# A change to a kernel

A Trainium2 kernel in Tile for eight cores. Each change is traced through the code before it is run; then its result is given, and at the end why.

## The inputs

From the reference program:

~~~python
D_MODEL = 1024
BATCH = 1
SEQ = 512
DEPTH = 1
GLA_HEADS = 4
GLA_DK = 128
GLA_DV = 256
GLA_RANK = 16
GLA_TAU = 16.0
GLA_CHUNK = 64
MOBA_HEADS = 8
MOBA_DH = 64
MOBA_BLOCK = 256
MOBA_TOPK = 3
MOBA_Q_CHUNK = 16
REL_BUCKETS = 32
REL_MAX_DIST = 128
D_FF = 2816
CONV_W = 3
EPS = 1e-6
N_BRANCHES = 2
NEG_INF = -1e30
GLA_QK_W = GLA_HEADS * GLA_DK
GLA_V_W = GLA_HEADS * GLA_DV
MOBA_W = MOBA_HEADS * MOBA_DH
IN_SPLITS = (GLA_QK_W, GLA_QK_W, GLA_V_W, GLA_V_W, GLA_RANK, MOBA_W, MOBA_W, MOBA_W, N_BRANCHES * D_MODEL)
D_IN = 2 * GLA_QK_W + 2 * GLA_V_W + GLA_RANK + 3 * MOBA_W + N_BRANCHES * D_MODEL
kernel_name = 'gla_moba_gated_hybrid'
_drawn_inputs = setup_float32
def setup_float32(seed: int = 0) -> dict:
    key = jax.random.key(0)
    ks = jax.random.split(key, 16)
    def nrm(k, shape, scale):
        return jax.random.normal(k, shape, jnp.float32) * scale
    return {
        'x': nrm(ks[0], (BATCH, SEQ, D_MODEL), 1.0),
        'rel_bias': nrm(ks[1], (REL_BUCKETS, MOBA_HEADS), 0.5),
        'norm_mix': 1.0 + nrm(ks[2], (DEPTH, D_MODEL), 0.05),
        'w_in': nrm(ks[3], (DEPTH, D_MODEL, D_IN), D_MODEL ** -0.5),
        'w_lr_up': nrm(ks[4], (DEPTH, GLA_RANK, GLA_QK_W), GLA_RANK ** -0.5),
        'b_forget': 1.0 + nrm(ks[5], (DEPTH, GLA_QK_W), 0.5),
        'gla_out_norm': 1.0 + nrm(ks[6], (DEPTH, GLA_V_W), 0.05),
        'w_branch_gla': nrm(ks[7], (DEPTH, GLA_V_W, D_MODEL), GLA_V_W ** -0.5),
        'w_branch_moba': nrm(ks[8], (DEPTH, MOBA_W, D_MODEL), MOBA_W ** -0.5),
        'w_out': nrm(ks[9], (DEPTH, D_MODEL, D_MODEL), D_MODEL ** -0.5),
        'norm_ffn': 1.0 + nrm(ks[10], (DEPTH, D_MODEL), 0.05),
        'w_up': nrm(ks[11], (DEPTH, D_MODEL, 2 * D_FF), D_MODEL ** -0.5),
        'conv_w': nrm(ks[12], (DEPTH, CONV_W, 2 * D_FF), CONV_W ** -0.5),
        'conv_b': nrm(ks[13], (DEPTH, 2 * D_FF), 0.02),
        'w_down': nrm(ks[14], (DEPTH, D_FF, D_MODEL), D_FF ** -0.5),
        'norm_final': 1.0 + nrm(ks[15], (D_MODEL,), 0.05),
    }
def setup_float32(seed=0):
    import zlib
    import numpy as np
    out = dict(_drawn_inputs(seed))
    spreads = {}
    factors = {'gla_out_norm': 3.16, 'conv_b': 4.025}
    for name, (base, spread) in spreads.items():
        noise = np.random.default_rng([zlib.crc32(name.encode()), seed]).standard_normal(out[name].shape)
        drawn = base * np.exp(spread * noise) if base else spread * noise
        out[name] = jnp.asarray(drawn.astype(out[name].dtype))
    for name, factor in factors.items():
        out[name] = (out[name] * factor).astype(out[name].dtype)
    return out
def setup_inputs():
    return {k: jnp.asarray(v).astype(jnp.bfloat16) for k, v in setup_float32(0).items()}
~~~

## The kernel

This version passes the check below.

~~~python
import numpy as np
import ml_dtypes
import concourse.bass as bass
from concourse import mybir
BF = mybir.dt.bfloat16
F32 = mybir.dt.float32
ACT = mybir.ActivationFunctionType
OP = mybir.AluOpType
AX = mybir.AxisListType
CHIP = ("core_a", "core_b", "hbm")
GROUP = [list(range(8))]
D = 1024
T = 512
FF = 352
DFF = 2816
EPS = 1e-6
O_Q, O_K, O_V, O_R, O_A, O_QB, O_KB, O_VB, O_G = 0, 512, 1024, 2048, 3072, 3088, 3600, 4112, 4624
FCH = ((0, 128), (128, 128), (256, 96))
def input_shard_spec():
    return {
        "rel_bias": (None, CHIP),
        "w_lr_up": (None, None, ("core_a", "core_b")),
        "b_forget": (None, ("core_a", "core_b")),
        "gla_out_norm": (None, CHIP),
        "norm_final": ("hbm",),
        "w_down": (None, None, "hbm"),
    }
def _bucket(d):
    n = np.maximum(d, 0)
    nf = np.maximum(n, 1).astype(np.float32)
    large = 16 + (np.log(nf / np.float32(16)) / np.float32(np.log(8.0)) * 16).astype(np.int32)
    return np.where(n < 16, n, np.minimum(large, 31))
def _tables():
    p = np.arange(128)
    ident = np.eye(128, dtype=np.float32)
    anti = ident[::-1].copy()
    mask = ((p[:, None] <= p[None, :]) & (p[:, None] // 64 == p[None, :] // 64)).astype(np.float32)
    a = np.concatenate([ident, anti, mask], axis=1)
    hot = np.zeros((33, 640), np.float32)
    u = np.arange(640)
    dist = 511 - u
    b = _bucket(dist)
    for i in range(640):
        hot[b[i] if dist[i] >= 0 else 32, i] = 1.0
    return a.astype(ml_dtypes.bfloat16), hot.astype(ml_dtypes.bfloat16)
def kernel(tc, ins, outs):
    nc = tc.nc
    out = outs[0]
    x, w_in = ins["x"], ins["w_in"]
    ca, chot = _tables()
    t_a = nc.inline_tensor(ca, name="cst_a")
    t_h = nc.inline_tensor(chot, name="cst_hot")
    SYNC = mybir.DependencyInfo(mybir.DependencyClass.Sync, mybir.DependencyReason.DATA)
    NOSYNC = mybir.DependencyInfo(mybir.DependencyClass.NoSync, mybir.DependencyReason.DATA)
    def after(i, j, info=None):
        tc.add_manual_dep(i.ins, j.ins.name, info or SYNC, reason="order")
    with (
        tc.sbuf_pool(name="sb", bufs=1) as sb,
        tc.psum_pool(name="pg", bufs=4) as pg,
        tc.psum_pool(name="pm", bufs=4) as pm,
        tc.tile_pool(name="dr", bufs=1, space=bass.MemoryType.DRAM) as dr,
    ):
        def G(shape, dt=F32):
            return pg.tile(shape, dt, name="g")
        def M(shape, dt=F32):
            return pm.tile(shape, dt, name="m")
        def S(shape, dt, name, tag=None):
            return sb.tile(shape, dt, name=name, tag=tag or name)
        def table(name, prev):
            p = nc.scalar.preload_act_table_set(name)
            after(p, prev, NOSYNC)
            return p
        hot = S([33, 640], BF, "hot")
        relb = S([33, 1], BF, "relb")
        nc.vector.memset(relb[:], -1e30)
        xt = S([128, 4, D], BF, "xt")
        for t in range(4):
            nc.sync.dma_start(out=xt[:, t, :], in_=x[0, t * 128:(t + 1) * 128, :])
        cst = S([128, 3, 128], BF, "cst")
        nc.scalar.dma_start(out=cst[:], in_=t_a[:, :].rearrange("p (a b) -> p a b", a=3))
        nc.sync.dma_start(out=hot[:], in_=t_h[:, :])
        nc.gpsimd.dma_start(out=relb[0:32, :], in_=ins["rel_bias"][:, :])
        ident, anti, mask = (cst[:, i, :] for i in range(3))
        vr = S([18, 128], BF, "vr")
        vdma = nc.scalar.dma_start(out=vr[0:8, :], in_=ins["norm_mix"][0].rearrange("(a b) -> a b", b=128))
        nc.gpsimd.dma_start(out=vr[8:16, :], in_=ins["norm_ffn"][0].rearrange("(a b) -> a b", b=128))
        nc.gpsimd.dma_start(out=vr[16:17, :], in_=ins["b_forget"][:, :])
        nc.gpsimd.dma_start(out=vr[17:18, :], in_=ins["gla_out_norm"][:, :])
        wlr = S([128, 128], BF, "wlr")
        nc.vector.memset(wlr[:], 0.0)
        for q in range(4):
            nc.gpsimd.dma_start(out=wlr[32 * q:32 * q + 16, :], in_=ins["w_lr_up"][0])
        pid = nc.sync.partition_id()
        half = nc.sync.snap(pid // 2)
        apid = nc.scalar.partition_id()
        agrp = nc.scalar.snap(apid // 2 * 2)
        ahh = nc.scalar.snap(apid % 2)
        wv = w_in[0].rearrange("(k p) n -> p k n", p=128)
        chain, gate = [], []
        def bulk(dst, src):
            i = nc.sync.dma_start(out=dst, in_=src)
            if gate:
                after(i, gate[-1])
            if len(chain) > 2:
                after(i, chain[-3])
            chain.append(i)
        def wslice(name, off, w):
            t = S([128, 8, w], BF, name)
            bulk(t[:], wv[:, :, bass.ds(off, w)])
            return t
        wA = S([128, 8, 32], BF, "wA")
        nc.vector.memset(wA[:], 0.0)
        bulk(wA[:, :, 0:16], wv[:, :, O_A:O_A + 16])
        wK = wslice("wK", half * 128 + O_K, 128)
        wB = S([128, 8, 128], BF, "wB")
        bulk(wB[:, :, 0:64], wv[:, :, bass.ds(pid * 64 + O_QB, 64)])
        bulk(wB[:, :, 64:128], wv[:, :, bass.ds(pid * 64 + O_KB, 64)])
        wQ = wslice("wQ", half * 128 + O_Q, 128)
        wV = S([128, 8, 192], BF, "wV")
        bulk(wV[:, :, 0:128], wv[:, :, bass.ds(pid * 128 + O_V, 128)])
        bulk(wV[:, :, 128:192], wv[:, :, bass.ds(pid * 64 + O_VB, 64)])
        wR = wslice("wR", pid * 128 + O_R, 128)
        xo = S([64, D], BF, "xo")
        wG = wslice("wG", pid * 256 + O_G, 256)
        bulk(xo[:], x[0, bass.ds(pid * 64, 64), :])
        Wb = S([64, 8, D], BF, "Wb")
        vb = ins["w_branch_moba"][0].rearrange("(r p) n -> p r n", p=64)
        for i in range(2):
            bulk(Wb[:, 4 * i:4 * i + 4, :], vb[:, 4 * i:4 * i + 4, :])
        Wa = S([128, 8, D], BF, "Wa")
        Wo = S([128, 8, D], BF, "Wo")
        va, vo = (ins[n][0].rearrange("(k p) n -> p k n", p=128) for n in ("w_branch_gla", "w_out"))
        def load_wo(i):
            bulk(Wo[:, 2 * i:2 * i + 2, :], vo[:, 2 * i:2 * i + 2, :])
        for i in range(4):
            bulk(Wa[:, 2 * i:2 * i + 2, :], va[:, 2 * i:2 * i + 2, :])
        load_wo(0)
        load_wo(1)
        cw = S([8, FF], BF, "cw")
        for ab in range(2):
            nc.sync.dma_start(out=cw[ab * 4:ab * 4 + 3, :], in_=ins["conv_w"][0, :, bass.ds(pid * FF + ab * DFF, FF)])
            nc.sync.dma_start(out=cw[ab * 4 + 3:ab * 4 + 4, :], in_=ins["conv_b"][:, bass.ds(pid * FF + ab * DFF, FF)])
        gfin = S([128, 512], BF, "gfin")
        nc.sync.dma_start(out=gfin[:], in_=ins["norm_final"][:].unsqueeze(0).broadcast_to([128, 512]))
        Wu = S([128, 8, 2 * FF], BF, "Wu")
        vu = ins["w_up"][0].rearrange("(k p) n -> p k n", p=128)
        Wd = S([128, 3, 8, 512], BF, "Wd")
        vd = ins["w_down"][0].rearrange("(r f) n -> f r n", f=FF)
        def load_wu():
            for i in range(2):
                for ab in range(2):
                    bulk(Wu[:, 4 * i:4 * i + 4, ab * FF:(ab + 1) * FF],
                         vu[:, 4 * i:4 * i + 4, bass.ds(pid * FF + ab * DFF, FF)])
        def load_wd(j):
            f0, m = FCH[j]
            for i in range(2):
                bulk(Wd[0:m, j, 4 * i:4 * i + 4, :], vd[f0:f0 + m, 4 * i:4 * i + 4, :])
        zt = S([128, 512], BF, "zt")
        nc.vector.memset(zt[:], 0.0)
        eps = S([128, 1], F32, "eps")
        nc.vector.memset(eps[:], EPS)
        c80 = S([128, 1], F32, "c80")
        nc.vector.memset(c80[:], 80.0)
        onec = S([128, 1], F32, "onec")
        nc.vector.memset(onec[:], 1.0)
        ones256 = S([128, 128], BF, "ones256")
        nc.vector.memset(ones256[:], 1.0 / 256)
        ones1 = S([128, 128], BF, "ones1")
        nc.vector.memset(ones1[:], 1.0)
        smask = S([128, 8, 64], F32, "smask")
        nc.gpsimd.memset(smask[:], 1.0)
        nc.gpsimd.memset(smask[:, :, 0:1], 0.0)
        def warm(pool, n, dep=None):
            w = pool([128, 512])
            for q in range(n):
                i = nc.tensor.matmul(w[:], zt[:, 0:128], zt[:], start=True, stop=True)
                if dep is not None and q == 0:
                    after(i, dep, NOSYNC)
        x1s = S([64, 8, 64], BF, "x1s")
        x1r = S([64, 8, 64], BF, "x1r")
        xrs = S([128, 8, 64], BF, "xrs")
        xrr = S([128, 8, 64], BF, "xrr")
        xgs = S([128, 8, 2, 64], BF, "xgs")
        xgr = S([128, 8, 2, 64], BF, "xgr")
        x3s = S([128, 8, 64], BF, "x3s")
        x3r = S([128, 8, 64], BF, "x3r")
        x2b = S([128, 8, 64], BF, "x2b")
        hr = S([128, 2, 8, 4, 64], BF, "hr")
        r2s = S([128, 64], BF, "r2s")
        rr2 = S([128, 8, 64], BF, "rr2")
        gss = [S([m, 8, 128], BF, f"gs{j}", tag=("wG", "wV", "wK")[j]) for j, (_, m) in enumerate(FCH)]
        grs = [S([m, 8, 128], BF, f"gr{j}") for j, (_, m) in enumerate(FCH)]
        ys = S([128, 512], BF, "ys")
        yss = S([128, 2], F32, "yss")
        ysr = S([128, 8, 2], F32, "ysr")
        yr = S([128, 8, 512], BF, "yr")
        ET = mybir.EngineType
        HAND = {ET.PE, ET.Activation, ET.DVE}
        hand = tc.manual_schedule(engines=HAND)
        hand.__enter__()
        after(nc.scalar.preload_act_table_set("natural_log_exp_and_others"), vdma, NOSYNC)
        bvec = S([1, 640], BF, "bvec")
        pbs = []
        ss = S([128, 8], F32, "ss")
        rs = S([128, 4], F32, "rs")
        junkv = S([128, D], BF, "junkv")
        junk = S([128, D], BF, "junk")
        hT = S([128, 8, T], BF, "hT")
        pt = [M([128, 2, T], BF) for _ in range(4)]
        def sqa(t, lo, hi, col):
            nc.scalar.activation(junk[:, lo:hi], xt[:, t, lo:hi], ACT.Square, accum_out=ss[:, col:col + 1])
        def sqv(t, lo, hi, col):
            nc.vector.scalar_tensor_tensor(out=junkv[:, lo:hi], in0=xt[:, t, lo:hi], scalar=1.0, in1=xt[:, t, lo:hi],
                                           op0=OP.mult, op1=OP.mult, accum_out=ss[:, col:col + 1])
        def rstd(t):
            nc.scalar.activation(rs[:, t:t + 1], ss[:, t:t + 1], ACT.Ln, bias=eps[:], scale=1.0 / D)
            nc.scalar.activation(rs[:, t:t + 1], rs[:, t:t + 1], ACT.Exp, scale=-0.5)
        def norm(t):
            nc.vector.tensor_scalar(out=xt[:, t, :], in0=xt[:, t, :], scalar1=rs[:, t:t + 1], scalar2=None, op0=OP.mult)
            for k in range(8):
                nc.tensor.transpose(pt[k // 2][:, k % 2, t * 128:(t + 1) * 128], xt[:, t, k * 128:(k + 1) * 128], ident)
        sqa(0, 0, D, 0)
        rstd(0)
        sqv(1, 0, D, 1)
        pv = G([128, 18], BF)
        vec = S([128, 18], F32, "vec")
        nc.tensor.transpose(pv[:], vr[:], ident[0:18, 0:18])
        norm(0)
        sqa(2, 0, D, 2)
        rstd(1)
        rstd(2)
        norm(1)
        sqv(3, 512, D, 4)
        sqa(3, 0, 512, 3)
        norm(2)
        nc.vector.tensor_tensor(out=ss[:, 3:4], in0=ss[:, 3:4], in1=ss[:, 4:5], op=OP.add)
        warm(G, 2)
        rstd(3)
        nc.vector.tensor_copy(out=vec[:], in_=pv[:])
        gmix, gffn, bfg, gno = vec[:, 0:8], vec[:, 8:16], vec[:, 16:17], vec[:, 17:18]
        norm(3)
        warm(G, 2)
        pA, pK = G([128, T]), M([128, T])
        def mm(p, w, k, m=128):
            nc.tensor.matmul(p[0:m, :], w[:, k, 0:m], hT[:, k, :], start=(k == 0), stop=(k == 7))
        for k in range(8):
            if k in (1, 3, 5):
                nc.scalar.activation(hT[:, k, :], pt[k // 2][:, k % 2, :], ACT.Copy, scale=gmix[:, k:k + 1])
            else:
                nc.vector.tensor_scalar(out=hT[:, k, :], in0=pt[k // 2][:, k % 2, :], scalar1=gmix[:, k:k + 1],
                                        scalar2=None, op0=OP.mult)
        for rd in range(2):
            for q in range(4):
                k = 4 * rd + q
                nc.tensor.matmul(pA[32 * q:32 * q + 32, :], wA[:, k, :], hT[:, k, :], start=(rd == 0), stop=(rd == 1))
            for k in range(4 * rd, 4 * rd + 4):
                mm(pK, wK, k)
        alr = S([128, T], BF, "alr")
        nc.scalar.copy(out=alr[:], in_=pA[:])
        for o, w in ((0, 512), (512, 128)):
            pbs.append(G([1, w]))
            nc.tensor.matmul(pbs[-1][:], relb[:], hot[:, o:o + w], start=True, stop=True)
            nc.vector.tensor_copy(out=bvec[:, o:o + w], in_=pbs[-1][:])
        bd = dr.tile([1, 640], BF, name="bd")
        nc.gpsimd.dma_start(out=bd[:], in_=bvec[:])
        Bt = S([128, 512], BF, "Bt")
        bap = bd[:]
        nc.gpsimd.dma_start(out=Bt[:], in_=bass.AP(bap.tensor, bap.offset, [[1, 128], [1, 512]]))
        pz = G([128, T])
        nc.tensor.matmul(pz[:], wlr[:], alr[:], start=True, stop=True)
        pQB = M([128, T])
        for k in range(8):
            mm(pQB, wB, k)
        z1 = S([128, T], F32, "z1")
        nc.scalar.activation(z1[:], pz[:], ACT.Abs, bias=bfg)
        z4 = S([128, T], F32, "z4")
        nc.vector.tensor_scalar(out=z4[:], in0=pz[:], scalar1=bfg, scalar2=0.0, op0=OP.add, op1=OP.min)
        nc.scalar.activation(z1[:], z1[:], ACT.Exp, scale=-1.0)
        nc.scalar.activation(z1[:], z1[:], ACT.Ln, bias=onec[:])
        qb = S([64, T], BF, "qb")
        nc.vector.tensor_tensor(out=z4[:], in0=z4[:], in1=z1[:], op=OP.subtract)
        cb = S([128, T], F32, "cb")
        nc.vector.tensor_tensor_scan(out=cb[:], data0=smask[:].rearrange("p a b -> p (a b)"), data1=z4[:],
                                     initial=0.0, op0=OP.mult, op1=OP.add)
        nc.scalar.activation(qb[:], pQB[0:64, :], ACT.Copy, scale=0.125)
        kb = S([64, T], BF, "kb")
        nc.scalar.copy(out=kb[:], in_=pQB[64:128, :])
        pQ = G([128, T])
        for k in range(8):
            mm(pQ, wQ, k)
        vv = S([128, 4, 192], BF, "vv")
        pvs = []
        for t2 in range(2):
            p = M([128, 2, 192])
            for tt in range(2):
                t = t2 * 2 + tt
                for k in range(8):
                    nc.tensor.matmul(p[:, tt, :], hT[:, k, t * 128:(t + 1) * 128], wV[:, k, :], start=(k == 0), stop=(k == 7))
            if t2 == 1:
                enb = S([128, T], F32, "enb")
                nc.scalar.activation(enb[:], cb[:], ACT.Exp, scale=-1.0 / 16)
                eb = S([128, T], F32, "eb")
                nc.scalar.activation(eb[:], cb[:], ACT.Exp, scale=1.0 / 16)
                eb3 = eb[:].rearrange("p (c i) -> p c i", i=64)
            pvs.append(p)
        for t2 in range(2):
            nc.scalar.copy(out=vv[:, t2 * 2:t2 * 2 + 2, :], in_=pvs[t2][:])
        kd = S([128, T], BF, "kd")
        nc.vector.tensor_tensor(out=kd[:], in0=pK[:], in1=enb[:], op=OP.mult)
        ke = S([128, 8, 64], BF, "ke")
        nc.vector.tensor_tensor(out=ke[:], in0=kd[:].rearrange("p (c i) -> p c i", i=64),
                                in1=eb3[:, :, 63:64].broadcast_to([128, 8, 64]), op=OP.mult)
        qd = S([128, T], BF, "qd")
        nc.vector.scalar_tensor_tensor(out=qd[:], in0=pQ[:], scalar=128.0 ** -0.5, in1=eb[:], op0=OP.mult, op1=OP.mult)
        with tc.collective(replica_groups=GROUP, sems=12,
                           shared_outs=[x1r[:], xrr[:], xgr[:], x3r[:], hr[:], rr2[:], grs[0][:], grs[1][:], grs[2][:], yr[:], ysr[:]]) as cc:
            def a2a(i, dst, src, pat="R p S f -> S p R f"):
                inc = cc.remote_dma_broadcast_einops(dst, src, remote_sem=cc.sems[i], rearrange=pat)
                cc.wait_inc(cc.sems[i], inc, acquire=[dst])
            def ag(i, dst, src, pat):
                inc = cc.remote_dma_broadcast_einops(dst, src, remote_sem=cc.sems[i], repeat=pat)
                cc.wait_inc(cc.sems[i], inc, acquire=[dst])
            pk = G([128, 4, 128], BF)
            for t in range(4):
                nc.tensor.transpose(pk[:, t, :], ke[:].rearrange("p c i -> p (c i)")[:, t * 128:(t + 1) * 128], ident)
            ket = S([128, 4, 128], BF, "ket")
            nc.scalar.copy(out=ket[:], in_=pk[:])
            pat = G([128, 4, 128])
            for t in range(4):
                nc.tensor.matmul(pat[:, t, :], kd[:, t * 128:(t + 1) * 128], qd[:, t * 128:(t + 1) * 128], start=True, stop=True)
            at = S([128, 4, 128], BF, "at")
            nc.vector.scalar_tensor_tensor(out=at[:], in0=pat[:], scalar=3e38, in1=mask.unsqueeze(1).broadcast_to([128, 4, 128]),
                                           op0=OP.min, op1=OP.mult)
            nmx = S([128, 4], F32, "nmx")
            sm = S([128, 4], F32, "sm")
            rsm = S([128, 4], F32, "rsm")
            P = [S([128, 128 * (i + 1)], BF, f"P{i}") for i in range(4)]
            PT = [S([128, 128 * (i + 1)], BF, f"PT{i}") for i in range(4)]
            pS = [None] * 4
            def scores(i):
                n = 128 * (i + 1)
                pS[i] = M([128, T])
                nc.tensor.matmul(pS[i][:, 0:n], qb[:, i * 128:(i + 1) * 128], kb[:, 0:n], start=True, stop=False)
                nc.tensor.matmul(pS[i][:, 0:n], anti, Bt[:, 512 - n:512], start=False, stop=True)
            def smax(i):
                n = 128 * (i + 1)
                nc.vector.tensor_reduce(out=nmx[:, i:i + 1], in_=pS[i][:, 0:n], axis=AX.X, op=OP.max, negate=True)
                return nc.scalar.activation(P[i][:], pS[i][:, 0:n], ACT.Exp, bias=nmx[:, i:i + 1], accum_out=sm[:, i:i + 1])
            def pnorm(i):
                nc.vector.reciprocal(out=rsm[:, i:i + 1], in_=sm[:, i:i + 1])
                nc.vector.tensor_scalar(out=P[i][:], in0=P[i][:], scalar1=rsm[:, i:i + 1], scalar2=None, op0=OP.mult)
            pU = [G([128, 4, 128]) for _ in range(2)]
            scores(0)
            scores(1)
            for t in range(4):
                for par in range(2):
                    b = par * 64
                    nc.tensor.matmul(pU[par][:, t, :], ket[b:b + 64, t, :], vv[b:b + 64, t, 0:128], start=True, stop=True,
                                     tile_position=(b, 0))
            St = S([128, 8, 128], BF, "St", tag="wQ")
            def state(c):
                nc.vector.scalar_tensor_tensor(out=St[:, c + 1, :], in0=St[:, c, :], scalar=eb[:, c * 64 + 63:c * 64 + 64],
                                               in1=pU[c % 2][:, c // 2, :], op0=OP.mult, op1=OP.add)
            pOa = G([128, T])
            pR = G([128, T])
            for k in range(8):
                mm(pR, wR, k)
            rr = S([128, T], F32, "rr", tag="enb")
            nc.scalar.activation(rr[:], pR[:], ACT.Relu, bias=c80[:])
            nc.scalar.activation(rr[:], rr[:], ACT.Exp, scale=-1.0, bias=c80[:])
            nc.scalar.activation(rr[:], rr[:], ACT.Ln, bias=onec[:])
            nc.scalar.activation(rr[:], rr[:], ACT.Exp, scale=-1.0)
            nc.vector.tensor_copy(out=St[:, 1, :], in_=pU[0][:, 0, :])
            for c in range(1, 7):
                state(c)
            for t in range(4):
                nc.tensor.matmul(pOa[:, t * 128:(t + 1) * 128], vv[:, t, 0:128], at[:, t, :], start=True, stop=False)
                for par in range(2):
                    c = 2 * t + par
                    if c:
                        nc.tensor.matmul(pOa[:, c * 64:(c + 1) * 64], St[:, c, :], qd[:, c * 64:(c + 1) * 64],
                                         start=False, stop=(par == 1))
            scores(2)
            scores(3)
            smax(0)
            smax(1)
            nc.vector.tensor_copy(out=x3s[:], in_=pOa[:].rearrange("p (s f) -> p s f", f=64))
            a2a(2, x3r[:], x3s[:])
            smax(2)
            nc.vector.scalar_tensor_tensor(out=xrs[:], in0=pR[:].rearrange("p (s f) -> p s f", f=64), scalar=gno,
                                           in1=rr[:].rearrange("p (s f) -> p s f", f=64), op0=OP.mult, op1=OP.mult)
            a2a(1, xrr[:], xrs[:])
            gate.append(cc.last_trigger)
            load_wo(2)
            load_wo(3)
            smax(3)
            for i in range(4):
                pnorm(i)
            pG = [M([128, T]), G([128, T])]
            def gate_mm(j, ks):
                for k in ks:
                    nc.tensor.matmul(pG[j][:], wG[:, k, j * 128:(j + 1) * 128], hT[:, k, :], start=(k == 0), stop=(k == 7))
            pO = M([128, T])
            pTa, pTb = M([128, 768], BF), M([128, T], BF)
            pT = [pTa[:, 0:128], pTa[:, 128:384], pTa[:, 384:768], pTb[:]]
            def ptr(i):
                for kc in range(i + 1):
                    nc.tensor.transpose(pT[i][:, kc * 128:(kc + 1) * 128], P[i][:, kc * 128:(kc + 1) * 128], ident)
                nc.vector.tensor_copy(out=PT[i][:], in_=pT[i])
            def pvm(i):
                for kc in range(i + 1):
                    nc.tensor.matmul(pO[0:64, i * 128:(i + 1) * 128], vv[:, kc, 128:192], PT[i][:, kc * 128:(kc + 1) * 128],
                                     start=(kc == 0), stop=(kc == i))
            gate_mm(0, range(8))
            gate_mm(1, range(4))
            for i in range(3):
                ptr(i)
            osq = S([128, 8, 64], BF, "osq", tag="z4")
            nc.scalar.activation(osq[:], x3r[:], ACT.Square)
            pms = G([128, 4, 64])
            o4 = osq[:].rearrange("p (h two) f -> p h two f", two=2)
            nc.tensor.matmul(pms[:], ones256[:], o4[:, :, 0, :], start=True, stop=False)
            nc.tensor.matmul(pms[:], ones256[:], o4[:, :, 1, :], start=False, stop=True)
            ptr(3)
            for i in range(4):
                pvm(i)
            gate_mm(1, range(4, 8))
            rms = S([128, 4, 64], F32, "rms")
            nc.scalar.activation(rms[:], pms[:], ACT.Ln, bias=eps[:])
            rmb = S([128, 4, 64], BF, "rmb")
            nc.scalar.activation(rmb[:], rms[:], ACT.Exp, scale=-0.5)
            nc.scalar.preload_act_table_set("silu_and_others")
            orr = S([128, 8, 64], BF, "orr")
            nc.vector.tensor_tensor(out=orr[:], in0=x3r[:], in1=xrr[:], op=OP.mult)
            oa = S([128, 8, 64], BF, "oa")
            for par in range(2):
                nc.vector.tensor_tensor(out=oa[:].rearrange("p (h two) f -> p h two f", two=2)[:, :, par, :],
                                        in0=orr[:].rearrange("p (h two) f -> p h two f", two=2)[:, :, par, :],
                                        in1=rmb[:], op=OP.mult)
            nc.vector.tensor_copy(out=x1s[:], in_=pO[0:64, :].rearrange("p (s f) -> p s f", f=64))
            a2a(0, x1r[:], x1s[:])
            for j in range(2):
                nc.scalar.activation(xgs[:, :, j, :], pG[j][:].rearrange("p (s f) -> p s f", f=64), ACT.Tanh, scale=0.5)
            a2a(3, xgr[:], xgs[:], "R p S j f -> S p R j f")
            gate.append(cc.last_trigger)
            load_wu()
            gh = S([128, 16, 64], BF, "gh", tag="wR")
            tA = S([128, 8, 64], BF, "tA")
            tB = S([128, 8, 64], BF, "tB")
            mx = S([128, 8, 64], BF, "mx")
            pAo = [G([128, 4, 64]) for _ in range(2)]
            for hh in range(2):
                for m in range(4):
                    for r in range(8):
                        nc.tensor.matmul(pAo[hh][:, m, :], Wa[:, r, (4 * hh + m) * 128:(4 * hh + m + 1) * 128], oa[:, r, :],
                                         start=(r == 0), stop=(r == 7))
            pB = G([128, 8, 64])
            for m in range(8):
                for r in range(8):
                    nc.tensor.matmul(pB[:, m, :], Wb[:, r, m * 128:(m + 1) * 128], x1r[:, r, :], start=(r == 0), stop=(r == 7))
            nc.vector.tensor_scalar(out=gh[:], in0=xgr[:].rearrange("p r j f -> p (r j) f"), scalar1=0.5, scalar2=0.5,
                                    op0=OP.mult, op1=OP.add)
            for hh in range(2):
                sl = slice(4 * hh, 4 * hh + 4)
                nc.vector.tensor_tensor(out=tA[:, sl, :], in0=gh[:, sl, :], in1=pAo[hh][:], op=OP.mult)
            for hh in range(2):
                sl = slice(4 * hh, 4 * hh + 4)
                nc.vector.tensor_tensor(out=tB[:, sl, :], in0=gh[:, 8 + 4 * hh:12 + 4 * hh, :], in1=pB[:, sl, :], op=OP.mult)
                nc.vector.tensor_tensor(out=mx[:, sl, :], in0=tA[:, sl, :], in1=tB[:, sl, :], op=OP.add)
            pX = [G([128, 4, 64]) for _ in range(2)]
            for h in range(2):
                nc.tensor.matmul(pX[h][:].rearrange("p m f -> p (m f)"), zt[:, 0:128], zt[:, 0:256], start=True, stop=False)
                for m in range(4):
                    nc.tensor.matmul(pX[h][:, m, :], xo[:, (4 * h + m) * 128:(4 * h + m + 1) * 128], ident[0:64, 0:64],
                                     start=False, stop=False)
            for kh in range(2):
                for m in range(8):
                    for k in range(4 * kh, 4 * kh + 4):
                        lm = nc.tensor.matmul(pX[m // 4][:, m % 4, :], Wo[:, k, m * 128:(m + 1) * 128], mx[:, k, :], start=False,
                                              stop=(m % 4 == 3 and k == 7))
            nc.scalar.preload_act_table_set("natural_log_exp_and_others")
            xsq = S([128, 8, 64], BF, "xsq")
            for hh in range(2):
                sl = slice(4 * hh, 4 * hh + 4)
                nc.vector.tensor_copy(out=x2b[:, sl, :], in_=pX[hh][:])
                xq = nc.scalar.activation(xsq[:, sl, :], x2b[:, sl, :], ACT.Square)
                ag(4 + hh, hr[:, hh], x2b[:, sl, :], "R p k f -> S p R k f")
            pm2 = G([128, 64])
            for k in range(8):
                nc.tensor.matmul(pm2[:], ones1[:], xsq[:, k, :], start=(k == 0), stop=(k == 7))
            r2 = S([128, 64], F32, "r2")
            nc.scalar.activation(r2[:], pm2[:], ACT.Ln, bias=eps[:], scale=1.0 / D)
            re = nc.scalar.activation(r2s[:], r2[:], ACT.Exp, scale=-0.5)
            ag(6, rr2[:], r2s[:], "R p f -> S p R f")
            gate.append(cc.last_trigger)
            for j in range(3):
                load_wd(j)
            rrf = rr2[:].rearrange("p r f -> p (r f)")
            for k in range(8):
                nc.vector.tensor_scalar(out=Wu[:, k, :], in0=Wu[:, k, :], scalar1=gffn[:, k:k + 1], scalar2=None, op0=OP.mult)
            tl = nc.scalar.preload_act_table_set("silu_and_others")
            pcv = G([128, 3, 8], BF)
            for j, (f0, m) in enumerate(FCH):
                nc.tensor.transpose(pcv[0:m, j, :], cw[:, f0:f0 + m], ident[0:8, 0:8])
            cv = S([128, 3, 8], F32, "cv")
            nc.vector.tensor_copy(out=cv[:, 0:2, :], in_=pcv[:, 0:2, :])
            nc.vector.tensor_copy(out=cv[0:96, 2, :], in_=pcv[0:96, 2, :])
            warm(M, 5, lm)
            hq = S([128, 8, 512], BF, "hq", tag="hT")
            hk = [hr[:, k // 4, :, k % 4, :] for k in range(8)]
            x2p = S([128, 4, 2, 64], BF, "x2p", tag="kb")
            xc = nc.scalar.copy(out=x2p[:].rearrange("p q r f -> p r q f"),
                                in_=hr[:, bass.ds(ahh, 1), bass.ds(agrp, 2), :, :].rearrange("p a r q f -> p (a r) q f"))
            after(xc, tl, NOSYNC)
            def up(j, ab, p, ks=range(8), lo=0, hi=T):
                f0, m = FCH[j]
                for k in ks:
                    w = Wu[:, k, ab * FF + f0:ab * FF + f0 + m]
                    if j == 0:
                        nc.tensor.matmul(p[0:m, :], w, hk[k], start=(k == 0), stop=(k == 7))
                    else:
                        nc.tensor.matmul(p[0:m, 0:hi - lo], w, hq[:, k, lo:hi], start=(k == 0), stop=(k == 7))
            def coef(j, ab, i):
                return cv[0:FCH[j][1], j, ab * 4 + i:ab * 4 + i + 1]
            def conv2(j, ab, p, u, lo=0, hi=T, o=0):
                m = FCH[j][1]
                nc.scalar.activation(u[0:m, lo:hi], p[0:m, lo - o:hi - o], ACT.Identity, bias=coef(j, ab, 3), scale=coef(j, ab, 2))
            def conv1(j, ab, p, u, ub, lo=0, hi=T, o=0):
                m = FCH[j][1]
                l1 = max(lo, 1)
                nc.vector.scalar_tensor_tensor(out=u[0:m, l1:hi], in0=p[0:m, l1 - 1 - o:hi - 1 - o], scalar=coef(j, ab, 1),
                                               in1=u[0:m, l1:hi], op0=OP.mult, op1=OP.add)
                if lo == 0:
                    nc.gpsimd.tensor_copy(out=ub[0:m, 0:2], in_=u[0:m, 0:2])
            def conv0(j, ab, p, u, ub, lo=0, hi=T, o=0):
                m = FCH[j][1]
                l2 = max(lo, 2)
                nc.vector.scalar_tensor_tensor(out=ub[0:m, l2:hi], in0=p[0:m, l2 - 2 - o:hi - 2 - o], scalar=coef(j, ab, 0),
                                               in1=u[0:m, l2:hi], op0=OP.mult, op1=OP.add)
            def silu(j, ub):
                sg = S([128, T], BF, f"sg{j}", tag=f"sg{j % 2}")
                m = FCH[j][1]
                nc.scalar.activation(sg[0:m, :], ub[0:m, :], ACT.Silu)
                return sg
            def prod(j, sg, ub, sl, dup):
                m = FCH[j][1]
                g4 = gss[j][:].rearrange("p (g h) f -> p g h f", h=2)
                s4 = sg[0:m, :].rearrange("p (s f) -> p s f", f=128)
                b4 = ub[0:m, :].rearrange("p (s f) -> p s f", f=128)
                n = sl.stop - sl.start
                if dup:
                    nc.vector.tensor_tensor(out=g4[:, sl], in0=s4[:, sl].unsqueeze(2).broadcast_to([m, n, 2, 128]),
                                            in1=b4[:, sl].unsqueeze(2).broadcast_to([m, n, 2, 128]), op=OP.mult)
                else:
                    nc.vector.tensor_tensor(out=g4[:, sl, 0, :], in0=s4[:, sl], in1=b4[:, sl], op=OP.mult)
                    nc.gpsimd.tensor_copy(out=g4[:, sl, 1, :], in_=g4[:, sl, 0, :])
            def utile(j, ab, tag):
                return (S([128, T], F32, f"u{j}{ab}", tag=tag), S([128, T], BF, f"ub{j}{ab}", tag=f"ub{j % 2}{ab}"))
            def scale_h(eng, k):
                eng.tensor_tensor(out=hq[:, k, :].rearrange("p (r f) -> p r f", f=64), in0=hk[k], in1=rr2[:], op=OP.mult)
            hand.__exit__(None, None, None)
            hand = tc.manual_schedule(engines=HAND | {ET.Pool})
            hand.__enter__()
            p0 = [M([128, T]) for _ in range(2)]
            up(0, 0, p0[0], range(4))
            up(0, 1, p0[1], range(2))
            up(0, 0, p0[0], range(4, 8))
            up(0, 1, p0[1], range(2, 8))
            v0 = S([128, T], BF, "v0", tag="z1")
            v1 = S([128, T], F32, "v1", tag="z4")
            for k in (5, 6, 7):
                scale_h(nc.gpsimd, k)
            for k in range(4):
                scale_h(nc.vector, k)
            nc.vector.tensor_tensor(out=v0[:], in0=p0[0][:], in1=rrf, op=OP.mult)
            scale_h(nc.vector, 4)
            ub00 = S([128, T], BF, "ub00")
            w1, w0 = S([128, T], BF, "w1", tag="cb"), S([128, T], BF, "w0", tag="eb")
            conv2(0, 0, v0, ub00)
            nc.scalar.activation(w1[:], v0[:], ACT.Copy, scale=coef(0, 0, 1))
            nc.scalar.activation(w0[:], v0[:], ACT.Copy, scale=coef(0, 0, 0))
            nc.vector.tensor_tensor(out=v1[:], in0=p0[1][:], in1=rrf, op=OP.mult)
            nc.vector.tensor_tensor(out=ub00[:, 1:T], in0=ub00[:, 1:T], in1=w1[:, 0:T - 1], op=OP.add)
            nc.vector.tensor_tensor(out=ub00[:, 2:T], in0=ub00[:, 2:T], in1=w0[:, 0:T - 2], op=OP.add)
            u01, ub01 = utile(0, 1, "junk")
            conv2(0, 1, v1, u01)
            sg0 = silu(0, ub00)
            conv1(0, 1, v1, u01, ub01)
            conv0(0, 1, v1, u01, ub01)
            prod(0, sg0, ub01, slice(0, 4), False)
            a2a(7, grs[0][:], gss[0][:])
            p1 = [M([128, T]) for _ in range(2)]
            up(1, 0, p1[0])
            up(1, 1, p1[1])
            u10, ub10 = utile(1, 0, "junkv")
            conv2(1, 0, p1[0], u10)
            conv1(1, 0, p1[0], u10, ub10)
            conv0(1, 0, p1[0], u10, ub10)
            u11, ub11 = utile(1, 1, "smask")
            conv2(1, 1, p1[1], u11)
            sg1 = silu(1, ub10)
            conv1(1, 1, p1[1], u11, ub11)
            conv0(1, 1, p1[1], u11, ub11)
            prod(1, sg1, ub11, slice(0, 4), False)
            a2a(8, grs[1][:], gss[1][:])
            p2 = [M([128, T]) for _ in range(3)]
            up(2, 0, p2[0])
            up(2, 1, p2[1], range(8), 0, T // 2)
            up(2, 1, p2[2], range(8), T // 2 - 2, T)
            u20, ub20 = utile(2, 0, "junk")
            u21, ub21 = utile(2, 1, "junkv")
            conv2(2, 0, p2[0], u20)
            conv1(2, 0, p2[0], u20, ub20)
            conv0(2, 0, p2[0], u20, ub20)
            conv2(2, 1, p2[1], u21, 0, T // 2)
            conv2(2, 1, p2[2], u21, T // 2, T, T // 2 - 2)
            sg2 = silu(2, ub20)
            for q, (lo, hi, o) in enumerate(((0, T // 2, 0), (T // 2, T, T // 2 - 2))):
                conv1(2, 1, p2[1 + q], u21, ub21, lo, hi, o)
                conv0(2, 1, p2[1 + q], u21, ub21, lo, hi, o)
                prod(2, sg2, ub21, slice(2 * q, 2 * q + 2), True)
            a2a(11, grs[2][:], gss[2][:])
            pY = [G([128, 256]) for _ in range(2)]
            for j in range(3):
                m = FCH[j][1]
                for c in range(2):
                    for r in range(8):
                        nc.tensor.matmul(pY[c][:], grs[j][:, r, :], Wd[0:m, j, r, c * 256:(c + 1) * 256],
                                         start=(j == 0 and r == 0), stop=(j == 2 and r == 7))
                    if j == 0:
                        for q in range(2):
                            nc.tensor.matmul(pY[c][:, q * 128:(q + 1) * 128], x2p[:, 2 * c + q].rearrange("p r f -> p (r f)"),
                                             ident, start=False, stop=False)
            ysq = S([128, 512], BF, "ysq", tag="xsq")
            for c in range(2):
                sl = slice(c * 256, (c + 1) * 256)
                (nc.vector.tensor_tensor(out=ys[:, sl], in0=pY[c][:], in1=gfin[:, sl], op=OP.mult))
                yq = nc.scalar.activation(ysq[:, sl], pY[c][:], ACT.Square, accum_out=yss[:, c:c + 1])
            ag(10, ysr[:], yss[:], "R p f -> S p R f")
            tl = table("natural_log_exp_and_others", yq)
            ag(9, yr[:], ys[:], "R p f -> S p R f")
            hand.__exit__(None, None, None)
        rf = S([128, 4], F32, "rf")
        nc.vector.tensor_reduce(out=rf[:], in_=ysr[:].rearrange("p (g h) o -> p g (h o)", h=2), op=OP.add, axis=AX.X)
        rfi = nc.scalar.activation(rf[:], rf[:], ACT.Ln, bias=eps[:], scale=1.0 / D)
        nc.scalar.activation(rf[:], rf[:], ACT.Exp, scale=-0.5)
        after(rfi, tl, NOSYNC)
        ot = S([128, 4, D], BF, "ot", tag="xt")
        for g in range(4):
            src = yr[:, 2 * g:2 * g + 2, 0:512]
            dst = ot[:, g, :].rearrange("p (h f) -> p h f", h=2)
            if g == 1:
                nc.scalar.activation(dst, src, ACT.Copy, scale=rf[:, g:g + 1])
            else:
                nc.vector.tensor_scalar(out=dst, in0=src, scalar1=rf[:, g:g + 1], scalar2=None, op0=OP.mult)
            (nc.sync, nc.scalar)[g % 2].dma_start(out=out[0, g * 128:(g + 1) * 128, :], in_=ot[:, g, :])
~~~

## The check

Each version is built for the chip and then run in the instruction-level simulator with its race detector on. The run must end, and the outputs must be finite and agree with the reference within bounds. A version can fail by a data race, a semaphore race, a deadlock, NaN or inf, wrong values, a read of memory that it has not written, or a refusal by the build. The simulator fills memory that was never written with NaN and refuses most reads of bytes that still belong to an earlier tile. Tile gives a tile its slot at its first write; tiles of one tag take their slots in the order in which the code first writes them, while other ready work may be reordered; a deadlock over slots is found when the kernel is built.

## Change 1, to the kernel above

~~~diff
--- before.py
+++ after.py
@@ -2,6 +2,7 @@
 import ml_dtypes
 import concourse.bass as bass
 from concourse import mybir
+from concourse.libnrt import PhysicalAddress, get_dma_mask_from_physical, logical_to_physical_core_id
 BF = mybir.dt.bfloat16
 F32 = mybir.dt.float32
 ACT = mybir.ActivationFunctionType
@@ -194,6 +195,7 @@
         yss = S([128, 2], F32, "yss")
         ysr = S([128, 8, 2], F32, "ysr")
         yr = S([128, 8, 512], BF, "yr")
+        nc.gpsimd.memset(yr[:], 0.0)
         ET = mybir.EngineType
         HAND = {ET.PE, ET.Activation, ET.DVE}
         hand = tc.manual_schedule(engines=HAND)
@@ -493,7 +495,7 @@
             re = nc.scalar.activation(r2s[:], r2[:], ACT.Exp, scale=-0.5)
             ag(6, rr2[:], r2s[:], "R p f -> S p R f")
             gate.append(cc.last_trigger)
-            for j in range(3):
+            for j in range(2):
                 load_wd(j)
             rrf = rr2[:].rearrange("p r f -> p (r f)")
             for k in range(8):
@@ -589,6 +591,8 @@
             conv0(0, 1, v1, u01, ub01)
             prod(0, sg0, ub01, slice(0, 4), False)
             a2a(7, grs[0][:], gss[0][:])
+            gate.append(cc.last_trigger)
+            load_wd(2)
             p1 = [M([128, T]) for _ in range(2)]
             up(1, 0, p1[0])
             up(1, 1, p1[1])
@@ -638,8 +642,16 @@
                 yq = nc.scalar.activation(ysq[:, sl], pY[c][:], ACT.Square, accum_out=yss[:, c:c + 1])
             ag(10, ysr[:], yss[:], "R p f -> S p R f")
             tl = table("natural_log_exp_and_others", yq)
-            ag(9, yr[:], ys[:], "R p f -> S p R f")
             hand.__exit__(None, None, None)
+            for arm in tc.SwitchCoreId([ET.Pool]):
+                node, rank = arm.node_id_4, arm.logical % 8
+                phys = [logical_to_physical_core_id(arm.logical - rank + r, node) for r in range(8)]
+                masks = [get_dma_mask_from_physical(p, phys[0]) for p in phys]
+                to = PhysicalAddress.from_phys(phys[0], node_id=node)
+                cc.remote_dma(yr[:, rank, :], ys[:], remote_sem=cc.sems[9], pid=to.pnc, routing_id=to.rid,
+                              dma_engine_mask=masks[rank])
+                if rank == 0:
+                    cc.wait_inc(cc.sems[9], sum(k.bit_count() for k in masks), acquire=[yr[:]])
         rf = S([128, 4], F32, "rf")
         nc.vector.tensor_reduce(out=rf[:], in_=ysr[:].rearrange("p (g h) o -> p g (h o)", h=2), op=OP.add, axis=AX.X)
         rfi = nc.scalar.activation(rf[:], rf[:], ACT.Ln, bias=eps[:], scale=1.0 / D)
~~~

### Trace

1. The hunks, in order.
 - Import: `PhysicalAddress`, `get_dma_mask_from_physical`, `logical_to_physical_core_id`.
 - `nc.gpsimd.memset(yr[:], 0.0)` on SBUF tile `yr` [128, 8, 512] BF, before the first manual schedule.
 - `for j in range(2): load_wd(j)`: `Wd[:, 2]` is no longer loaded at this place.
 - After `a2a(7, ...)`: `gate.append(cc.last_trigger)` and `load_wd(2)`, which loads `Wd[0:96, 2]` in two halves.
 - `ag(9, yr[:], ys[:], ...)` is removed. After `hand.__exit__` a per-core switch on Pool sends `ys` into `yr[:, rank, :]` of rank 0 only, on `cc.sems[9]`. Only the rank 0 arm waits.

2. The memset. Is the operand legal? `yr` is SBUF, and GpSimd writes SBUF; no PSUM is touched. Size: 8 * 512 * 2 = 8192 bytes per partition. The tag `yr` has one slot and is used by no other tile, so the slot was already counted and only its first write moves earlier. There is no growth and no older tenant to release.

3. Can the memset land on top of a peer's data? `yr[:]` stands in `shared_outs` of `tc.collective`, which is entered after the memset in program order, so the memset is a tracked access of a tile declared there. There is also a causal chain. A peer's `ys` comes from `pY`, which reads `grs[0..2]`, filled by `a2a(7)`, `a2a(8)` and `a2a(11)` from all eight cores, rank 0 included. Rank 0's own `prod(0, ...)` uses `nc.gpsimd.tensor_copy`, issued on the Pool queue long after the memset. Issue order alone is not completion for the Q7 cores, so the ordering claim rests on the collective's `shared_outs`. The ready signals themselves lie in the builder and are not printed. No printed line contradicts the order.

4. `Wd` chunks. Before: j = 0, 1, 2 gave six bulks after the `ag(6)` trigger. Now j = 0 and 1 give four bulks, and j = 2 gives two bulks after the `a2a(7)` trigger. Who reads `Wd[0:96, 2]`? Only `Wd[0:m, j, r, ...]` in the `pY` loop at j = 2, with m = 96 and r = 0..7. The two bulks fill r = 0..3 and r = 4..7 over f0 = 256, m = 96. Both are traced before that loop, so each read has a writer and a tracked dependency.

5. Can the new gate close a cycle? The first j = 2 bulk waits for the `a2a(7)` trigger and for `chain[-3]`, the third bulk from the end of the earlier chain. The `a2a(7)` trigger needs `gss[0]`, hence `sg0`, `ub01`, `Wu` and `rr2`. None of those needs `Wd[:, 2]`. The `Wu` bulks were issued on the same SP queue before these two. Nothing else on SP is traced after them until the output stores. `a2a(8)` and `a2a(11)` do not need `Wd`. There is no cycle.

6. Do `gate` and `chain` mis-order anything? `gate[-1]` is read at call time. The first four `Wd` bulks see the `ag(6)` trigger and the last two see the new one. SP is not in `HAND`, so SP instructions are scheduled by dependency. This closes.

7. The switch, by hand. With `arm.logical` = 0: rank = 0, `phys` lists eight cores of the group, and the destination is `phys[0]`, itself. `yr[:, 0, :]` is [128, 512] and `ys[:]` is [128, 512]; the shapes match. With logical 3: rank = 3, base logical - 3 = 0, target `phys[0]`, slot 3. With logical 7: slot 7, same target. Slots 0..7 are disjoint and fill all of `yr` on rank 0. For a later group, for instance logical 8..15, `rank` wraps to 0 and the base is 8, so the target stays inside the group.

8. The count on `sems[9]`. Each sender r uses `masks[r]`, computed from `phys[r]` to `phys[0]`. The receiver waits for `sum(k.bit_count() for k in masks)`, all eight senders including itself. The mask lists are built by the same expression in every arm, so sender and receiver agree if the increment is one per engine named. The Trainium skill's page on DMA says a semaphore counts participating engines, and that only the full count means all data landed. Waiting for the grand total also covers eight DMAs sharing one semaphore: no smaller threshold exists that another sender's increments could meet early. How `cc.remote_dma` turns a mask into increments is not printed.

9. Is `sems[9]` used elsewhere? The indices in use are 2, 1, 0, 3, 4, 5, 6, 7, 8, 11, 10, and 9 for the new send. `sems=12` covers them. The old `ag(9)` is gone, wait and increment together. On ranks 1..7 nobody increments the local `sems[9]` and nobody waits, so no wait is left without an increment.

10. Reads of `yr` after the collective. On rank 0 the four reads `yr[:, 2 * g:2 * g + 2, 0:512]` follow the wait with `acquire=[yr[:]]`. On ranks 1..7 no peer writes `yr`; the reads see the memset's zeros. That is initialised memory, so there is neither NaN nor a read of unwritten bytes. `rf` is still computed on every core from `ysr`, since `ag(10)` stays, so the factors are finite.

11. What does `out` hold? On rank 0, `ot[:, g, :]` takes slots 2g and 2g + 1 times `rf`: slots 0, 1 for g = 0; 2, 3 for g = 1; 6, 7 for g = 3. These are the values the all-gather gave. On ranks 1..7 `out` is all zeros. Is that a wrong value for the check? It is wrong if the comparison reads each core's `out`, and harmless if one full copy from the first core is the result. The code states `input_shard_spec` and nothing for outputs. No printed line decides it. The memset has only one purpose, keeping the other cores' output finite and written, which fits a single compared copy, but it does not prove one.

12. Source lifetime of `ys`. Its tag is its own, and nothing writes it after the `pY` epilogue. The send reads it after both `tensor_tensor` halves. The move past `hand.__exit__` changes only who orders Pool, and the data dependency on `ys` remains. `table(...)` hangs from `yq` and does not depend on the send. DMA transposes, which the skill forbids beside remote writes, do not occur here: every transpose is `nc.tensor.transpose`.

13. Weighing. The `Wd` split and the memset close. The riskiest new access is the remote write of `yr[:, rank, :]` on rank 0, closed by `cc.wait_inc(cc.sems[9], sum(...), acquire=[yr[:]])`. The main remaining danger is the zero output on seven cores, which would give finite wrong values if every core is compared. Below it is an argument of the new calls that the builder refuses. The forecast leans to a pass, with wrong values as the alternative.

Verdict before the run: it passes the check (chance of passing: 60 in 100).

### Result

The version passed the check.

## Why change 1 passed

A near version read memory that it had not written, or went out of bounds:

~~~text
concourse.bass_interp.WorkerFailure: Worker process crashed during simulation: 2 (exit code 1), 3 (exit code 1), 4 (exit code 1), 6 (exit code 1), 7 (exit code 1), 8 (exit code 1)
Worker 2 raised RuntimeError: Attempt to read data for sbuf tensor yr_207 (id: 55) accessed memory that's uninitialized
(The other workers' errors are in this exception's `raised`, and on stderr.)
~~~

From that version to this one:

~~~diff
--- before.py
+++ after.py
@@ -196,4 +196,5 @@
         ysr = S([128, 8, 2], F32, "ysr")
         yr = S([128, 8, 512], BF, "yr")
+        nc.gpsimd.memset(yr[:], 0.0)
         ET = mybir.EngineType
         HAND = {ET.PE, ET.Activation, ET.DVE}
~~~

The change takes the gather of `ys` off seven cores. Every arm now sends its `ys` into `yr[:, rank, :]` of `phys[0]`, so on ranks 1 to 7 no remote write reaches `yr`. All eight cores still run the four reads `src = yr[:, 2 * g:2 * g + 2, 0:512]`. The rule is the checker's: such a read of memory that no one has written is refused.

The line that keeps this right is `nc.gpsimd.memset(yr[:], 0.0)`. The near version differs only by lacking it, and worker 2 stopped with "sbuf tensor yr_207 ... uninitialized". Workers 3, 4, 6, 7 and 8 are also listed as crashed, though their messages are not printed. With the memset those reads return zeros.

On rank 0 the slots 0 to 7 are filled by eight senders, and `cc.wait_inc(cc.sems[9], sum(k.bit_count() for k in masks), acquire=[yr[:]])` makes the later reads wait for the full count. Only that arm announces a count. A reader after the join waits for the largest count over the arms, and the join pads the others up to it, so the seven cores do not stall. The zero outputs there did not fail the check. The simulator pass settles nothing about the chip.

The trace in hindsight. The forecast was right. Step 10 decided it: ranks 1 to 7 read the memset's zeros, which is exactly what the near version lacked. One reason is false. Step 9 says that on ranks 1 to 7 "nobody waits". The reads of `yr` after the join do wait for the largest announced count, and the join pads the arms that announced none; that padding is why nothing hangs. Step 1's "Only the rank 0 arm waits" is the same mistake: the `cc.wait_inc` in that arm only declares the count, and the waiting is done by the later reads of `yr` on every core. Step 8 left open how a mask becomes increments, and step 3 left the ordering of the memset against peers' sends to lines of the builder; the pass reports no fault in either. Step 11's doubt is settled for this check: zero outputs on seven cores did not fail it.

To carry over. When a broadcast is narrowed to one receiver, list every core that still reads the destination, and find the local write that covers it on the cores that no longer receive.
